# A change to a kernel

A Trainium2 kernel in raw Bass. Each change is traced through the code before it is run; then its result is given, and at the end why.

## The inputs

From the reference program:

~~~python
D_MODEL = 1024
BATCH = 1
SEQ = 512
DEPTH = 2
DEC_BATCH = 8
DEC_SEQ = 1
PAST_LEN = 1024
PAGE_SIZE = 128
N_HEADS = 16
HEAD_DIM = 64
KV_HEADS_A = 4
KV_HEADS_B = 2
G_A = N_HEADS // KV_HEADS_A
G_B = N_HEADS // KV_HEADS_B
IDX_HEADS = 8
IDX_DIM = 64
TOPK_MAX = 256
WINDOW = 128
Q_BLOCK = 128
N_BUCKETS = 32
MAX_DISTANCE = 128
D_FF = 4 * D_MODEL
ALPHA = (2 * DEPTH) ** 0.25
BETA = (8 * DEPTH) ** -0.25
N_A_LAYERS = (DEPTH + 1) // 2
N_B_LAYERS = DEPTH // 2
LN_EPS = 1e-5
NEG = -1e30
ATTN_SCALE = HEAD_DIM ** -0.5
IDX_SCALE = IDX_HEADS ** -0.5 * IDX_DIM ** -0.5
A_SIZES = [N_HEADS * HEAD_DIM, KV_HEADS_A * HEAD_DIM, KV_HEADS_A * HEAD_DIM, IDX_HEADS * IDX_DIM, IDX_DIM, IDX_HEADS]
A_IN = sum(A_SIZES)
A_SPLIT_POINTS = [int(c) for c in np.cumsum(A_SIZES)[:-1]]
B_SIZES = [N_HEADS * HEAD_DIM, KV_HEADS_B * HEAD_DIM, KV_HEADS_B * HEAD_DIM]
B_IN = sum(B_SIZES)
B_SPLIT_POINTS = [int(c) for c in np.cumsum(B_SIZES)[:-1]]
~~~

The reference program's inputs, by name, type and shape:

~~~text
x_prompt: float32 [1, 512, 1024]
x_sample: float32 [8, 1, 1024]
cache_k: float32 [1, 80, 128, 4, 64]
cache_v: float32 [1, 80, 128, 4, 64]
cache_idx_k: float32 [1, 80, 128, 64]
state_win_k: float32 [1, 8, 128, 2, 64]
state_win_v: float32 [1, 8, 128, 2, 64]
page_table: int32 [8, 8]
rel_bias_table: float32 [32, 16]
a_w_in: float32 [1, 1024, 2120]
a_w_out: float32 [1, 1024, 1024]
a_idx_ln_g: float32 [1, 64]
a_idx_ln_b: float32 [1, 64]
b_w_in: float32 [1, 1024, 1280]
b_w_out: float32 [1, 1024, 1024]
b_sink: float32 [1, 16]
ln1_g: float32 [2, 1024]
ln1_b: float32 [2, 1024]
ln2_g: float32 [2, 1024]
ln2_b: float32 [2, 1024]
mlp_w1: float32 [2, 1024, 4096]
mlp_w2: float32 [2, 4096, 1024]
~~~

## The kernel

This version passes the check below. Parts that the changes do not touch are left out, as marked.

~~~python
from contextlib import ExitStack
import math
import numpy as np
import concourse.bass as bass
from concourse import mybir
F32 = mybir.dt.float32
F32R = mybir.dt.float32r
I32 = mybir.dt.int32
ALU = mybir.AluOpType
ACT = mybir.ActivationFunctionType
AXX = mybir.AxisListType.X
P = 128
D = 1024
KT = D // P
SEQ, DB = 512, 8
TOK = SEQ + DB
TG = TOK // 2
NH, HD = 16, 64
PAST, PAGE = 1024, 128
NPG = PAST // PAGE
POOL_PAGES = 80
IDXH = 8
TOPK_P, TOPK_S = 128, 256
# ... lines 24 to 26 left out
TAKEN = -3.0e38
EPS = 1e-5
QSCALE = HD ** -0.5
ISCALE = IDXH ** -0.5 * HD ** -0.5
QT = SEQ // P
NATW = HD + IDXH + 256
PAIRS = NH // 2
A_IN, A_OUT, MLP0, B_IN, B_OUT, MLP1, U_END = 0, 14, 22, 86, 96, 104, 168
CHUNKS = 4
# ... lines 36 to 55 stand in the diff
    return p, p + 8
class Turns:
    def __init__(self, blocks):
        self.steps = []
        for t in range(QT):
# ... lines 61 to 77 left out
C_ID, C_ONE, C_CAUS, C_WIN, C_WD, C_BLK, C_END = 0, 128, 256, 384, 640, 704, 832
# ... lines 79 to 105 left out
def program(nc, io):
    with ExitStack() as ctx:
        words = [0]
        base = nc.sbuf_base
        usable = nc.sbuf_usable_end
        def place(name, shape, dt=F32, at=None):
            n = int(np.prod(shape[1:]))
            if at is None:
                at = words[0]
                words[0] += (n + 7) // 8 * 8
            off = (base + 31) // 32 * 32 + 4 * at
            assert off + 4 * n <= usable, (name, off + 4 * n, usable)
            return nc.alloc_sbuf_tensor_at(name, shape, dt, offset=off)
        def sem(name):
            return ctx.enter_context(nc.semaphore(name))
        UQ = place("UQ", [P, 14, TOK])
# ... lines 122 to 127 stand in the diff
        KVR = place("KVR", [P, 3, NPG, 256], at=xw)
        BT = place("BT", [P, NH, 512], at=xw + 16640)
        KVB = place("KVB", [P, 4, NPG, 256], at=xw + 16640)
        VNEW = place("VNEW", [1, DB, 256], at=xw + 3 * 2048)
        hw = words[0]
        HH = place("HH", [P, KT, TOK], F32R)
        HL = place("HL", [P, KT, TOK], F32R)
        IK = place("IK", [P, 4, 1025], at=hw)
        SR = place("SR", [HD, 1025], at=hw + 4104)
        ORD = place("ORD", [P, 1025], at=hw + 4104)
# ... lines 138 to 150 stand in the diff
        rw = words[0]
        RL = place("RL", [P, TOK])
        S32 = place("S32", [P, TOK])
        PTD = place("PTD", [P, NPG, P], at=rw)
        NAT = place("NAT", [P, 5, NATW])
        kw = words[0]
# ... lines 157 to 161 left out
        WN = place("WN", [P, KT, NATW])
        SC = place("SC", [P, 3, 512], at=ww)
        RS = place("RS", [P, 2, 512], at=ww + 1536)
        VW = place("VW", [P, DB, P], at=ww)
# ... lines 166 to 173 left out
        CST = place("CST", [P, C_END])
# ... lines 175 to 179 left out
        LNP = place("LNP", [P, 4, 2, KT])
# ... lines 181 to 183 left out
        WB = place("WB", [HD, P])
# ... lines 185 to 191 left out
        KST = place("KST", [P, 5, 6])
        KMV = place("KMV", [P, 5, 2])
# ... lines 194 to 196 left out
        NMX = place("NMX", [P, 3, 8])
        SM = place("SM", [P, 3, 8])
        SKE = place("SKE", [P, 3, 8])
        DST = place("DST", [P, 4])
        PNEW = place("PNEW", [1, P])
# ... lines 202 to 212 left out
        PS = ctx.enter_context(nc.psum_tensor("PS", [P, 8, 512], F32))
        PSF = PS[:].rearrange("p a b -> p (a b)")
        bskew = nc.dram_tensor("bias_skewed", [P, NH, SKEW], F32, kind="Internal").ap()
        bseq = nc.dram_tensor("bias_seq", [16, 640], F32, kind="Internal").ap()
        x_in = [sem(f"x_in{q}") for q in range(4)]
        cst_in = sem("cst_in")
# ... lines 219 to 226 stand in the diff
        outs = sem("outs")
        hi_done = sem("hi_done")
        lo_pool, lo_dve = sem("lo_pool"), sem("lo_dve")
        unit_done = sem("unit_done")
        ev_act, ev_dve = sem("ev_act"), sem("ev_dve")
        relu_done = sem("relu_done")
        hh_done, hl_done = sem("hh_done"), sem("hl_done")
        x_hi, x_lo = sem("x_hi"), sem("x_lo")
        nat_mm, nat_ev = sem("nat_mm"), sem("nat_ev")
# ... lines 236 to 240 left out
        ds_mm, ds_relu, ds_sum = sem("ds_mm"), sem("ds_relu"), sem("ds_sum")
# ... lines 242 to 246 left out
        kv_used = sem("kv_used")
        dl_mm, d_mx, d_exp, d_p = sem("dl_mm"), sem("d_mx"), sem("d_exp"), sem("d_p")
        dt_mm, dt_ev, do_mm, do_hi, do_lo = (sem("dt_mm"), sem("dt_ev"), sem("do_mm"),
# ... lines 250 to 256 stand in the diff
        q_ev, sq_done, sqs_done = sem("q_ev"), sem("sq_done"), sem("sqs_done")
        stat_mm, dsq, var_d, std_d = sem("stat_mm"), sem("dsq"), sem("var_d"), sem("std_d")
# ... lines 259 to 263 left out
        vt_mm, vt_ev = sem("vt_mm"), sem("vt_ev")
        own = sem("own")
# ... lines 266 to 294 stand in the diff
        def quad_banks(j):
            return PS[:, j:j + 5:4, 0:TG]
# ... lines 297 to 299 left out
        def _(sp):
            def load_unit(u, slot):
# ... lines 302 to 310 stand in the diff
                sp.dma_start(WN[:, k, :], io["wn"][:, k, :]).then_inc(x_in[q], 16)
                sp.dma_start(X32[:, k, :], io["xT"][:, k, :]).then_inc(x_in[q], 16)
            for dst, src in ((CST[:], io["cst"]), (CH[:], io["csth"][:, 640:]),
                             (CHS[:], io["csth"][:, 0:640]), (TAB[:], io["table"]),
                             (TREP[:], io["trep"]), (LNP[:], io["lnp"]), (IGB[:], io["igb"]),
                             (SNK[:], io["snk"]), (SND[:], io["snd"]), (HSF[:], io["hst"])):
                sp.dma_start(dst, src).then_inc(cst_in, 16)
            load_unit(0, 0)
            load_unit(1, 1)
            sp.wait_ge(pt_in, 16)
            with sp.Fori(4 - IDX_SP, 4) as c:
                for pg in range(NPG):
# ... lines 323 to 351 stand in the diff
                    load_unit(i * 2 + s, s)
            for g in range(2):
                for q in range(4):
                    sp.wait_ge(x_new, 24 + 4 * g + q + 1)
                    sp.wait_ge(x_odd, 24 + 4 * g + q + 1)
                    k, c = slice(2 * q, 2 * q + 2), slice(TG * g, TG * g + TG)
                    sp.dma_start(io["yT"][:, k, c], X32[:, k, c]).then_inc(outs, 16)
            sp.wait_ge(outs, 16 * (9 + 8))
        @block.gpsimd
        def _(pool):
            nc.gpsimd.memset(NAT[:, 4, :], 0.0).then_inc(z_nat, 1)
            nc.gpsimd.memset(QB[:], 0.0).then_inc(z_qb, 1)
            pool.wait_ge(pt_in, 16)
            for half in range(2):
                with pool.Fori(0, 4 - half * IDX_SP) as c:
                    for pg in range(NPG):
                        load_index_page(pool, half, c, pg, idx_in)
            def low_part(u, slot):
# ... lines 370 to 400 stand in the diff
                                        CST[:, C_WIN:C_WIN + 2 * P], ALU.add
                                        ).then_inc(bwin, 1)
            pool.wait_ge(unit_done, B_IN)
            pool.dma_start(KW[:, :, 0:P], io["swk"]).then_inc(win_in, 16)
# ... lines 405 to 407 left out
            nc.gpsimd.memset(QB[:, 0:DB * 144], 0.0).then_inc(z_qb, 1)
# ... lines 409 to 413 left out
        def _(pe):
            def unit(u, slot, hi, lo, waits=None):
                for k in range(KT):
                    if waits and k in waits:
                        waits[k]()
                    for w, parts in ((WHI, (hi, lo)), (WLO, (hi,))):
                        for x in parts:
                            for g in range(2):
                                mm = pe.matmul(PS[:, 2 * slot + g, 0:TG], w[:, slot, k, :],
                                               x[:, k, TG * g:TG * g + TG],
                                               start=(k == 0 and w is WHI and x is hi),
# ... lines 425 to 435 stand in the diff
                elif u < POOL_LO[1]:
                    pe.wait_ge(lo_pool, u + 1 - POOL_LO[0])
                else:
                    pe.wait_ge(lo_dve, u + 1 - LO_SKIP)
            def part(bank, slot, k, g, hi, lo, done=None):
                for w, parts in ((slot_hi[slot], (hi, lo)), (slot_lo[slot], (hi,))):
                    for x in parts:
                        mm = pe.matmul(PS[:, bank, 0:TG], w[:, k, :],
# ... lines 444 to 446 left out
                if k == KT - 1 and done is not None:
                    mm.then_inc(done, 1)
            def first_mean(n, ev):
                pe.wait_ge(ev_dve, ev + 1)
                for g in range(2):
                    mm = pe.matmul(PS[:, 4 + g, 0:TG], ones, YA[:, 0, TG * g:TG * g + TG],
                                   start=True, stop=True)
                mm.then_inc(mp_mm, 1)
# ... lines 455 to 639 left out
            for u in range(STATIC_UNITS):
                if u == 2:
# ... lines 642 to 649 left out
                    pe.transpose(PS[0:HD, 6, 0:DB], WD[:], CST[0:DB, 0:DB]).then_inc(kit_mm, 1)
# ... lines 651 to 653 left out
                if u == 6:
                    for n, (c0, c1) in enumerate(spans):
                        pe.wait_ge(ds_relu, n + 1)
                        mm = pe.matmul(PSF[:, 2048 + c0:2048 + c1], WB[:], SR[:, c0:c1],
                                       start=True, stop=True)
                    mm.then_inc(ds_sum, 1)
                wait_lo(u)
                if u >= 2:
# ... lines 662 to 690 stand in the diff
                             PD[:, k * P:(k + 1) * P], ident)
# ... lines 692 to 721 stand in the diff
            first_quad(1, B_IN, 64)
            def input_units(i0, i1):
                with pe.Fori(i0, i1) as i:
                    for s in range(2):
                        pe.wait_ge(lo_dve, i * 2 + (B_IN + s + 1 - LO_SKIP))
                        pe.wait_ge(ev_act, i * 2 + (A_OUT + s - 1))
                        unit(None, s, XH, XL)
            for s in range(2):
                wait_lo(B_IN + 4 + s)
                pe.wait_ge(ev_act, A_OUT + 2 + 2 * s)
                unit(None, s, XH, XL)
            pe.wait_ge(ev_act, A_OUT + 2)
            for t in range(QT):
                pe.transpose(PS[:, 4, t * P:(t + 1) * P], UQ[:, 5, t * P:(t + 1) * P], ident)
            pe.transpose(PS[0:DB, 5, 0:P], UQ[:, 5, SEQ:TOK], ident).then_inc(vt_mm, 1)
            input_units(3, 5)
            pe.wait_ge(ev_act, A_OUT + 10)
            pe.wait_ge(vt_ev, 5)
            def sample_b(i):
                if i == -1:
# ... lines 742 to 744 left out
                    for b in range(DB):
                        mm = pe.matmul(PS[:, 6, 0:P], QB[:, b * P:(b + 1) * P],
# ... lines 747 to 766 left out
        def _(act):
            def high_part(u, slot, static=True):
                if isinstance(u, int):
                    act.wait_ge(raw_in[slot], 16 * (u // 2 + 1))
                    if u >= 2:
                        act.wait_ge(unit_done, u - 1)
                nc.scalar.activation(WHI[:, slot], WRAW[:, slot], ACT.Copy).then_inc(hi_done, 1)
            def banks(slot):
                return PS[:, 2 * slot:2 * slot + 2, 0:TG]
# ... lines 776 to 913 left out
            def prompt_attention(tn, sink, between=None):
                n0 = tn.n0
                def exps(i):
                    t, p, pairs, lo, hi = tn.steps[i]
                    act.wait_ge(smx, n0 + i + 1)
                    for j, (e, g, at) in enumerate(tn.heads_at(i)):
                        x = PB[:, i % 3, at:at + (hi - lo) * P]
                        ins = nc.scalar.activation(x, x, ACT.Exp, bias=NMX[:, i % 3, j:j + 1],
                                                   accum_out=SM[:, i % 3, j:j + 1])
                    if sink:
                        x = SKE[:, i % 3, 0:2 * pairs]
                        ins = nc.scalar.activation(x, x, ACT.Exp)
                    ins.then_inc(pexp, 1)
                def turned(i):
                    t, p, pairs, lo, hi = tn.steps[i]
                    w = pairs * (hi - lo) * P
                    act.wait_ge(pt_mm, n0 + i + 1)
                    if i >= 2:
                        act.wait_ge(o_mm, n0 + i - 1)
                    nc.scalar.activation(
                        PTB[:, i % 2, :].rearrange("p (e w) -> p e w", e=2)[:, :, 0:w],
                        PS[:, 4:6, 0:w], ACT.Copy).then_inc(pt_ev, 1)
                def out_high(i):
                    t, p, pairs, lo, hi = tn.steps[i]
                    act.wait_ge(o_mm, n0 + i + 1)
                    nc.scalar.activation(
                        XH[:, p:p + pairs, t * P:(t + 1) * P],
                        PS[:, 6 + i % 2, 0:pairs * P].rearrange("p (g q) -> p g q", q=P),
                        ACT.Copy).then_inc(o_hi, 1)
                exps(0)
                exps(1)
                if between:
                    between(-1)
                for i in range(tn.N + 1):
                    if i < tn.N:
                        turned(i)
                    if i + 2 < tn.N:
                        exps(i + 2)
                    if between:
                        between(i)
                    if i >= 1:
                        out_high(i - 1)
# ... lines 956 to 974 left out
            for u in range(STATIC_UNITS):
# ... lines 976 to 987 left out
                if u == 6:
                    act.wait_ge(ds_sum, 1)
                    nc.scalar.activation(DS[:], PSF[:, 2048:2048 + 1025], ACT.Copy,
                                         scale=float(ISCALE)).then_inc(ds_ev, 1)
                    act.dma_start(ORD[:], io["ord"]).then_inc(ord_in, 16)
                act.wait_ge(unit_done, u + 1)
                high_part(u + 2, u % 2)
                if u < 6:
                    nc.scalar.activation(UQ[:, u, :].rearrange("p (g t) -> p g t", g=2),
                                         banks(u % 2), ACT.Copy).then_inc(ev_act, 1)
                else:
                    nc.scalar.activation(UQ[:, u, :].rearrange("p (g t) -> p g t", g=2),
                                         banks(u % 2), ACT.Copy, scale=QSCALE
                                         ).then_inc(ev_act, 1)
                if u == 2:
                    act.wait_ge(kit_mm, 1)
                    nc.scalar.activation(KIT[:, 0:512], PS[:, 4, :], ACT.Copy
                                         ).then_inc(kit_ev, 1)
                    nc.scalar.activation(KIT[:, 512:520], PS[:, 5, 0:DB], ACT.Copy
                                         ).then_inc(kit_ev, 1)
                    nc.scalar.activation(
# ... lines 1009 to 1031 stand in the diff
            act.wait_ge(kid, 1)
            act.dma_start(io["kip"], KID[:, 0:QT, 0, :]).then_inc(outs, 16)
# ... lines 1034 to 1039 stand in the diff
            act.wait_ge(dt_mm, 1)
# ... lines 1041 to 1060 stand in the diff
                act.wait_ge(unit_done, B_IN + j + 1)
                nc.scalar.activation(UQ[:, 4 + j, :].rearrange("p (g t) -> p g t", g=2),
                                     quad_banks(j), ACT.Copy,
                                     scale=QSCALE if j >= 2 else 1.0).then_inc(ev_act, 1)
            def query_units(i0, i1):
                with act.Fori(i0, i1) as i:
                    for s in range(2):
                        act.wait_ge(unit_done, i * 2 + (B_IN + s + 1))
                        nc.scalar.activation(
                            UQ[:, bass.ds(i * 2 + (4 + s), 1), :].rearrange(
                                "p o (g t) -> p (o g) t", g=2),
                            banks(s), ACT.Copy, scale=QSCALE).then_inc(ev_act, 1)
# ... lines 1073 to 1079 left out
            nc.scalar.activation(NAT[0:DB, 4, 0:P], PS[0:DB, 5, 0:P], ACT.Copy).then_inc(vt_ev, 1)
# ... lines 1081 to 1111 left out
        def _(dve):
# ... lines 1113 to 1118 left out
            def low_part(u, slot):
                if isinstance(u, int):
                    dve.wait_ge(hi_done, u + 1)
                V.tensor_tensor(WLO[:, slot], WRAW[:, slot], WHI[:, slot].bitcast(F32),
                                ALU.subtract).then_inc(lo_dve, 1)
            def banks(slot):
                return PS[:, 2 * slot:2 * slot + 2, 0:TG]
# ... lines 1126 to 1178 left out
            def last_units(n, b, ev, residual, nxt):
# ... lines 1180 to 1255 left out
                def x_low(g, q):
                    if last:
                        return
                    c = slice(TG * g, TG * g + TG)
                    k = slice(2 * q, 2 * q + 2)
                    dve.wait_ge(x_hi, 8 * n + 4 * g + q + 2)
# ... lines 1262 to 1267 stand in the diff
                                           scalar=float(ALPHA), in1=banks(0), op0=ALU.mult,
                                           op1=ALU.add).then_inc(ev_dve, 1)
                else:
                    V.tensor_tensor(halves(YA[:, 0, :]), halves(YA[:, 0, :]), banks(0), ALU.add
# ... lines 1272 to 1360 left out
            def prompt_attention(tn, sink, between=None):
                n0 = tn.n0
                def softmax_in(i):
                    t, p, pairs, lo, hi = tn.steps[i]
                    w = (hi - lo) * P
# ... lines 1366 to 1373 stand in the diff
                        add = BT[:, h, off:off + w]
                        lg = 1024 * (i % 2) + at
                        ins = V.tensor_tensor_reduce(out=PB[:, i % 3, at:at + w],
                                                     in0=PSF[:, lg:lg + w], in1=add,
                                                     scale=1.0, scalar=TAKEN,
# ... lines 1379 to 1485 left out
            for n, (t, h) in enumerate(items):
# ... lines 1487 to 1493 left out
                if h == 0:
                    ins = V.tensor_scalar(SC[:, t - 1, 0:w], RS[:, n % 2, 0:w], wi, None, ALU.mult)
                else:
                    ins = V.scalar_tensor_tensor(out=SC[:, t - 1, 0:w], in0=RS[:, n % 2, 0:w],
                                                 scalar=wi, in1=SC[:, t - 1, 0:w],
                                                 op0=ALU.mult, op1=ALU.add)
                ins.then_inc(is_acc, 1)
# ... lines 1501 to 1508 left out
            left = [(t, i) for t in range(1, QT) for i in range(TOPK_P // 8)]
            def prompt_rounds(count):
                for _ in range(min(count, len(left))):
                    t, i = left.pop(0)
                    sc = SC[:, t - 1, 0:(t + 1) * P]
                    take_rounds(sc, P, 1)
                    if i == TOPK_P // 8 - 1:
                        to_mask(sc, MK[:, t, 0:(t + 1) * P]).then_inc(top_p, 1)
            def count_from(src, junk, r, threshold):
# ... lines 1518 to 1525 stand in the diff
            for r in range(DIGITS):
                if r:
                    after(V.tensor_tensor(TB[:, 1:2], TB[:, 0:1], HSB[:, r:r + 1], ALU.bitwise_xor))
                count_from(DS[:], MSK[:], r, TF[:, 1:2] if r else HSF[:, 0:1])
                prompt_rounds(1)
# ... lines 1531 to 1550 left out
            for i in range(STEPS):
# ... lines 1552 to 1559 left out
                                                 scalar=STEP[i], in1=TF[:, 0:1], op0=ALU.mult,
                                                 op1=ALU.add))
# ... lines 1562 to 1568 stand in the diff
            for gp in range(2):
                for e in range(2):
                    r = slice(HD * e, HD * e + HD)
                    o = gp * 136 + 4 * e
# ... lines 1573 to 1579 stand in the diff
                    after(V.tensor_tensor_reduce(out=PD[:], in0=logits, in1=MSK[:], scale=1.0,
# ... lines 1581 to 1587 left out
            def sample_normalise(n, probs, sink):
                dve.wait_ge(d_exp, n)
                if sink:
                    after(V.tensor_tensor(DST[:, 2:3], DST[:, 2:3], DST[:, 3:4], ALU.add))
# ... lines 1592 to 1608 stand in the diff
                with dve.Fori(i0, i1) as i:
                    for s in range(2):
                        dve.wait_ge(hi_done, i * 2 + (B_IN + s + 3))
                        low_part(None, s)
            low_parts(2, 3)
            dve.wait_ge(ev_act, A_OUT + 1)
# ... lines 1615 to 1618 left out
            dve.wait_ge(ev_act, A_OUT + 10)
            dve.wait_ge(z_qb, 3)
            qv = QB[:, 0:DB * 144].rearrange("p (b x) -> p b x", x=144)
            for e in range(2):
                r = slice(HD * e, HD * e + HD)
                ins = V.tensor_copy(qv[r, :, 8 * e:8 * e + 8],
                                    UQ[r, 6:14, SEQ:TOK].rearrange("p j b -> p b j"))
            ins.then_inc(qb_ready, 1)
            dve.wait_ge(bwin, NH)
# ... lines 1628 to 1704 left out
    io, feeds = {}, {}
    for n, v in arrays.items():
        feeds[n] = np.ascontiguousarray(v)
        io[n] = nc.dram_tensor(n, v.shape, mybir.dt.from_np(v.dtype), kind="ExternalInput").ap()
    for n, s in out_shapes.items():
        io[n] = nc.dram_tensor(n, s, F32, kind="ExternalOutput").ap()
# ... lines 1711 to 1722 left out
~~~

## The check

Each version is built for the chip and then run in the instruction-level simulator with its race detector on. The run must end, and the outputs must be finite and agree with the reference within bounds. A version can fail by a data race, a semaphore race, a deadlock, NaN or inf, wrong values, a read of memory that it has not written, or a refusal by the build. The simulator fills memory that was never written with NaN and refuses most reads of bytes that still belong to an earlier tile.

## Change 1, to the kernel above

~~~diff
--- before.py
+++ after.py
@@ -36,20 +36,26 @@
 SKEW = 768
 POOL_LO = (8, 16)
 LO_SKIP = POOL_LO[1] - POOL_LO[0]
-KV_PLACE = (0, 1, 2, 3, 7, 8, 4, 5, 6, 7, 8, 4, 5, 3, 6, 7)
+K_ORDER = (0, 2, 4, 6, 1, 3, 5, 7)
+KV_PLACE = (9, 10, 7, 8, 0, 1, 2, 3, 4, 5, 6, 9, 10, 7, 8, 11)
+PLACES = 12
+KV_SPLIT = ((8, 8), (8, 8), (8, 8), (0, 8), (8, 8), (8, 8), (0, 8), (0, 8),
+            (4, 6), (4, 6), (4, 6), (5, 7), (5, 7), (5, 7), (5, 7), (4, 6))
+V_ORDER = (8, 9, 10, 15, 11, 12, 13, 14)
 DIGITS, STEPS = 8, 3
 STEP = (128.0 / 2048, 8.0 / 2048, 1.0 / 2048)
-SLOT_OF = (0, 1, 2, 3, 4, 5, 6, 7, 9, 10, 11)
-SP_FROM = (0, 0, 8, 8, 8, 6) + 10 * (5,)
+SLOT_OF = (1, 2, 3, 4, 5, 6, 7, 8, 10, 11, 12)
 IDX_SP = 2
 LAST_SLOTS, FIRST_SLOTS = (2, 3, 0, 1), (4, 5, 2, 3)
-STATIC_UNITS = 12
+STATIC_UNITS = 14
+def kv_pages(n):
+    a, b = KV_SPLIT[n]
+    return (0, a), (a, b), (b, NPG)
 def kv_wait(n):
     mine = [m for m in range(n + 1) if KV_PLACE[m] == KV_PLACE[n]]
-    by_sp = sum(NPG - SP_FROM[m] for m in mine)
-    return KV_PLACE[n], 16 * (NPG * len(mine) - by_sp), 16 * by_sp
+    return [16 * sum(kv_pages(m)[q][1] - kv_pages(m)[q][0] for m in mine) for q in range(3)]
 def kv_before(n):
-    return max([m + 1 for m in range(n) if KV_PLACE[m] == KV_PLACE[n]], default=0)
+    return max([m // 4 * 4 + 4 for m in range(n) if KV_PLACE[m] == KV_PLACE[n]], default=0)
 def a_heads(p):
     return 8 * (p // 4) + p % 4, 8 * (p // 4) + p % 4 + 4
 def b_heads(p):
@@ -122,6 +128,7 @@
         YA = place("YA", [P, KT, TOK], at=6 * TOK)
         SEQS = place("SEQS", [16, 640], at=12 * TOK)
         X32 = place("X32", [P, KT, TOK])
+        KVX = place("KVX", [P, 2, NPG, 256], at=14 * TOK)
         xw = words[0]
         XH = place("XH", [P, KT, TOK], F32R)
         XL = place("XL", [P, KT, TOK], F32R)
@@ -138,13 +145,14 @@
         QB = place("QB", [P, 2176], at=hw + 4104 + 1032)
         PB = place("PB", [P, 3, 1024], at=hw)
         PTB = place("PTB", [P, 2, 1024], at=hw + 3072)
-        OV = place("OV", [NH, DB, 256], at=hw + 4104 + 1032)
+        OV = place("OV", [112, 2, 256], at=hw + 4104 + 1032)
         KVI = place("KVI", [P, 2, NPG, 256], at=hw)
         MK = place("MK", [P, QT, 512], F32R, at=0)
         PD = place("PD", [P, 1025], at=hw + 4096)
         PDW = place("PDW", [P, P], at=hw + 7344)
         KW = place("KW", [P, DB, 129], at=hw + 6304)
         words[0] = xw + 16640 + NH * 512
+        KVW = place("KVW", [P, NPG, 256], at=words[0])
         WRAW = place("WRAW", [P, 2, KT, P])
         WHI = place("WHI", [P, 2, KT, P], F32R)
         WLO = place("WLO", [P, 2, KT, P], F32R)
@@ -219,8 +227,10 @@
         pt_in = sem("pt_in")
         raw_in = [sem("raw_in0"), sem("raw_in1")]
         idx_in, idx_sp = sem("idx_in"), sem("idx_sp")
-        kv_pool = [sem(f"kv_pool{i}") for i in range(9)]
-        kv_sp = [sem(f"kv_sp{i}") for i in range(9)]
+        kv_sp = [sem(f"kv_sp{i}") for i in range(PLACES)]
+        kv_pool = [sem(f"kv_pool{i}") for i in range(PLACES)]
+        kv_act = [sem(f"kv_act{i}") for i in range(PLACES)]
+        x_back = sem("x_back")
         vnew_in = sem("vnew_in")
         toe_out, toe_skew, toe_in = sem("toe_out"), sem("toe_skew"), sem("toe_in")
         win_in, vwin_in = sem("win_in"), sem("vwin_in")
@@ -250,7 +260,7 @@
                                              sem("do_hi"), sem("do_lo"))
         qk_mm, smx, pexp, pnorm = sem("qk_mm"), sem("smx"), sem("pexp"), sem("pnorm")
         pt_mm, pt_ev, idr_ready = sem("pt_mm"), sem("pt_ev"), sem("idr_ready")
-        ov_mm, ov_ev = sem("ov_mm"), sem("ov_ev")
+        ov_ev = sem("ov_ev")
         o_mm, o_hi, o_lo = sem("o_mm"), sem("o_hi"), sem("o_lo")
         mp_mm, mp_ev, d0_done, pre_done = (sem("mp_mm"), sem("mp_ev"), sem("d0_done"),
                                            sem("pre_done"))
@@ -266,29 +276,33 @@
         own_p = sem("own_p")
         def kv_place(n):
             pl = KV_PLACE[n]
-            return KVB[:, pl] if pl < 4 else KVR[:, pl - 4] if pl < 7 else KVI[:, pl - 7]
+            return (KVB[:, pl] if pl < 4 else KVR[:, pl - 4] if pl < 7 else
+                    KVI[:, pl - 7] if pl < 9 else KVX[:, pl - 9] if pl < 11 else KVW[:])
         def load_page(eng, n, pg):
-            pl, b = KV_PLACE[n], n % DB
+            pl, b = KV_PLACE[n], K_ORDER[n] if n < DB else n - DB
+            done = kv_sp if eng is nc.sync else kv_pool if eng is nc.gpsimd else kv_act
             cache = io["cacheK"] if n < DB else io["cacheV"]
             dst = kv_place(n)[:, bass.ds(pg, 1), :]
             page = eng.value_load(PT[0:1, bass.ds(pg + b * NPG, 1)],
                                   min_val=0, max_val=POOL_PAGES - 1)
             eng.dma_start(dst.rearrange("p o n -> p (o n)"),
                           cache[bass.ds(page, 1), :, :].rearrange("o p n -> (o p) n")
-                          ).then_inc((kv_sp if eng is nc.sync else kv_pool)[pl], 16)
+                          ).then_inc(done[pl], 16)
         def load_index_page(eng, half, c, pg, done):
             page = eng.value_load(PT[0:1, bass.ds(c * 16 + (8 * half + pg), 1)],
                                   min_val=0, max_val=POOL_PAGES - 1)
             eng.dma_start(IK[HD * half:HD * half + HD, bass.ds(c, 1), pg * P:(pg + 1) * P],
                           io["cacheI"][bass.ds(page, 1), :, :].rearrange("o d k -> d o k")
                           ).then_inc(done, 16)
-        def wait_place(eng, n):
-            if n == 4:
-                eng.wait_ge(ds_sum, 1)
-            if n == 6:
-                eng.wait_ge(unit_done, A_OUT)
-            if kv_before(n):
-                eng.wait_ge(kv_used, kv_before(n))
+        def load_values(eng, q):
+            eng.wait_ge(unit_done, A_OUT)
+            for n in V_ORDER:
+                if n == 15:
+                    eng.wait_ge(lo_pool, LO_SKIP)
+                if kv_before(n):
+                    eng.wait_ge(kv_used, kv_before(n))
+                with eng.Fori(*kv_pages(n)[q]) as pg:
+                    load_page(eng, n, pg)
         turns_a = Turns(lambda t: (0, t + 1))
         turns_b = Turns(lambda t: (max(t - 1, 0), t + 1))
         turns_b.n0 = turns_a.N
@@ -302,9 +316,6 @@
                 sp.dma_start(WRAW[:, slot, :, :].rearrange("p k m -> p (k m)"),
                              io["wall"][bass.ds(u, 1), :, :].rearrange("o p n -> (o p) n")
                              ).then_inc(raw_in[slot], 16)
-            def load_bias(pl):
-                h = slice(4 * pl, 4 * pl + 4)
-                sp.dma_start(BT[:, h, :], bskew[:, h, 127:127 + 512]).then_inc(toe_in, 16)
             sp.dma_start(PT[:], io["pt"]).then_inc(pt_in, 16)
             for q in range(4):
                 k = slice(2 * q, 2 * q + 2)
@@ -323,29 +334,28 @@
                     load_index_page(sp, 1, c, pg, idx_sp)
             sp.wait_ge(seq_ev, 1)
             sp.dma_start(bseq, SEQS[:]).then_inc(toe_out, 16)
+            sp.wait_ge(nat_mm, 5)
+            sp.wait_ge(x_hi, 1)
+            sp.wait_ge(x_lo, 1)
             with sp.Fori(1, POOL_LO[0] // 2 + 1) as i:
                 for s in range(2):
                     sp.wait_ge(lo_dve, i * 2 + (s - 1))
                     load_unit(i * 2 + s, s)
-                for b in range(2):
-                    for q in range(2):
-                        load_page(sp, b, i * 2 + (q - 2))
-            with sp.Fori(POOL_LO[0] // 2 + 1, POOL_LO[1] // 2 + 1) as i:
+                    for n in ((4, 5), (0, 1))[s]:
+                        for q in range(2):
+                            load_page(sp, n, i * 2 + (q - 2))
+            sp.wait_ge(ds_mm, 3)
+            with sp.Fori(0, NPG) as pg:
+                load_page(sp, 2, pg)
+            with sp.Fori(POOL_LO[0] // 2 + 1, POOL_LO[1] // 2) as i:
                 for s in range(2):
                     sp.wait_ge(lo_pool, i * 2 + (s - 1 - POOL_LO[0]))
                     load_unit(i * 2 + s, s)
-            sp.wait_ge(ds_sum, 1)
-            for n in range(5, 2 * DB):
-                wait_place(sp, n)
-                with sp.Fori(SP_FROM[n], NPG) as pg:
-                    load_page(sp, n, pg)
-                if n == DB + 1:
-                    sp.wait_ge(toe_skew, 16 * 4)
-                    for pl in range(3):
-                        sp.wait_ge(kv_used, pl + 1)
-                        load_bias(pl)
-            sp.wait_ge(kv_used, KV_PLACE.index(3, 4) + 1)
-            load_bias(3)
+            load_values(sp, 0)
+            sp.wait_ge(kv_used, 2 * DB)
+            for s in range(2):
+                load_unit(POOL_LO[1] + s, s)
+            sp.dma_start(X32[:], io["xT"]).then_inc(x_back, 16)
             with sp.Fori(POOL_LO[1] // 2 + 1, U_END // 2) as i:
                 for s in range(2):
                     sp.wait_ge(lo_dve, i * 2 + (s - 1 - LO_SKIP))
@@ -370,31 +380,21 @@
                 pool.wait_ge(hi_done, u + 1)
                 nc.gpsimd.tensor_tensor(WLO[:, slot], WRAW[:, slot], WHI[:, slot].bitcast(F32),
                                         ALU.subtract).then_inc(lo_pool, 1)
-            for n in (2, 3):
+            for n in (6, 7):
                 with pool.Fori(0, NPG) as pg:
                     load_page(pool, n, pg)
             pool.wait_ge(ds_mm, 3)
             nc.gpsimd.memset(QB[:], 0.0).then_inc(z_qb, 1)
-            wait_place(pool, 4)
-            with pool.Fori(0, 4) as pg:
-                load_page(pool, 4, pg)
-            for u in range(POOL_LO[0], POOL_LO[0] + 2):
+            with pool.Fori(0, NPG) as pg:
+                load_page(pool, 3, pg)
+            for u in range(*POOL_LO):
                 low_part(u, u % 2)
-                for q in range(2):
-                    load_page(pool, 4, 4 + 2 * (u % 2) + q)
-            with pool.Fori(POOL_LO[0] // 2 + 1, POOL_LO[1] // 2) as i:
-                for s in range(2):
-                    low_part(i * 2 + s, s)
-                    load_page(pool, 5, i * 2 + (s - POOL_LO[0] - 2))
-            for n in range(6, 2 * DB):
-                wait_place(pool, n)
-                with pool.Fori(0, SP_FROM[n]) as pg:
-                    load_page(pool, n, pg)
-                if n == DB - 1:
-                    pool.wait_ge(nat_ev, 5)
-                    for b in range(DB):
-                        pool.dma_start(VNEW[0:1, b, :], NAT[b:b + 1, 4, HD + IDXH:NATW]
-                                       ).then_inc(vnew_in, 16)
+            pool.wait_ge(nat_ev, 5)
+            pool.wait_ge(unit_done, A_OUT)
+            for b in range(DB):
+                pool.dma_start(VNEW[0:1, b, :], NAT[b:b + 1, 4, HD + IDXH:NATW]
+                               ).then_inc(vnew_in, 16)
+            load_values(pool, 1)
             pool.wait_ge(ev_dve, 16)
             for h in range(NH):
                 nc.gpsimd.tensor_tensor(BT[:, h, 256:512], BT[:, h, 256:512],
@@ -425,11 +425,14 @@
                                                stop=(k == KT - 1 and w is WLO))
                 mm.then_inc(unit_done, 1)
             def wait_kv(n):
-                pl, by_pool, by_sp = kv_wait(n)
+                pl = KV_PLACE[n]
+                by_sp, by_pool, by_act = kv_wait(n)
+                if by_sp:
+                    pe.wait_ge(kv_sp[pl], by_sp)
                 if by_pool:
                     pe.wait_ge(kv_pool[pl], by_pool)
-                if by_sp:
-                    pe.wait_ge(kv_sp[pl], by_sp)
+                if by_act:
+                    pe.wait_ge(kv_act[pl], by_act)
             def wait_lo(u):
                 if u < POOL_LO[0]:
                     pe.wait_ge(lo_dve, u + 1)
@@ -662,29 +665,33 @@
                     pe.wait_ge(ev_act, u - 1)
                 slot = 2 * (u - 6)
                 unit(u, u % 2, XH, XL, {0: lambda: digit(slot), 4: lambda: digit(slot + 1)})
-            with pe.Fori(STATIC_UNITS // 2, A_OUT // 2) as i:
-                for s in range(2):
-                    pe.wait_ge(lo_pool, i * 2 + (s + 1 - POOL_LO[0]))
-                    pe.wait_ge(ev_act, i * 2 + (s - 1))
-                    unit(None, s, XH, XL)
             pe.wait_ge(ev_act, A_OUT)
             pe.wait_ge(qb_ready, 1)
             pe.wait_ge(is_relu, len(items))
             for c0, c1 in spans:
                 pe.matmul(PSF[:, c0:c1], TREP[:], ohd[:, c0:c1], start=True, stop=False)
-            for b in range(DB):
-                wait_kv(b)
+            for quad in (range(0, 4), range(4, 8)):
+                for n in quad:
+                    wait_kv(n)
                 for gp in range(2):
-                    end = b == DB - 1 and gp == 1
-                    q = QB[:, (2 * b + gp) * P:(2 * b + gp + 1) * P]
-                    for half in range(2):
-                        mm = pe.matmul(PSF[:, 512 * half:512 * half + 512], q,
-                                       kv_place(b)[:, 4 * half:4 * half + 4, gp * P:(gp + 1) * P],
-                                       start=False, stop=end)
-                    last = pe.matmul(PSF[:, 1024:1025], q, UQ[:, 4 + gp, SEQ + b:SEQ + b + 1],
-                                     start=False, stop=end)
-                mm.then_inc(kv_used, 1)
-            last.then_inc(dl_mm, 1)
+                    end = quad[0] == 4 and gp == 1
+                    for c0 in (0, 512, 1024):
+                        for n in quad:
+                            b = K_ORDER[n]
+                            r = slice(32 * (b // 2), 32 * (b // 2) + 32)
+                            q = QB[:, (2 * b + gp) * P + r.start:(2 * b + gp) * P + r.stop]
+                            if c0 < 1024:
+                                mm = pe.matmul(PSF[r, c0:c0 + 512], q,
+                                               kv_place(n)[:, c0 // P:c0 // P + 4,
+                                                           gp * P:(gp + 1) * P],
+                                               start=False, stop=end)
+                                if gp == 1 and c0 == 512:
+                                    mm.then_inc(kv_used, 1)
+                            else:
+                                mm = pe.matmul(PSF[r, 1024:1025], q,
+                                               UQ[:, 4 + gp, SEQ + b:SEQ + b + 1],
+                                               start=False, stop=end)
+            mm.then_inc(dl_mm, 1)
             pe.wait_ge(d_p, 1)
             for k in range(NPG):
                 pe.transpose(PS[:, 4 + k // 4, (k % 4) * P:(k % 4 + 1) * P],
@@ -692,30 +699,37 @@
             pe.transpose(PS[0:1, 6, 0:P], PD[:, 1024:1025], ident).then_inc(dt_mm, 1)
             pe.wait_ge(dt_ev, 1)
             pe.wait_ge(vnew_in, 16 * DB)
+            def sample_out(b):
+                return PS[32 * (b % 4):32 * (b % 4) + NH, 4 + b // 4, 0:256]
             for b in range(DB):
-                n = DB + b
-                wait_kv(n)
-                o = PSF[0:NH, 2048 + 256 * b:2048 + 256 * b + 256]
-                rows = slice(NH * b, NH * b + NH)
+                pe.matmul(sample_out(b), PNEW[0:1, NH * b:NH * b + NH], VNEW[0:1, b, :],
+                          start=True, stop=False)
+            for quad in (range(0, 4), range(4, 8)):
+                for b in quad:
+                    wait_kv(DB + b)
                 for k in range(NPG):
-                    mm = pe.matmul(o, PTD[:, k, rows], kv_place(n)[:, k, :], start=(k == 0),
-                                   stop=False)
-                mm.then_inc(kv_used, 1)
-                pe.matmul(o, PNEW[0:1, rows], VNEW[0:1, b, :], start=False, stop=True
-                          ).then_inc(ov_mm, 1)
-            for b in range(DB):
-                pe.wait_ge(ov_ev, b // 2 + 1)
-                for gp in range(2):
-                    c = (2 * b + gp) * NH
-                    mm = pe.transpose(PS[:, 0, c:c + NH], OV[:, b, gp * P:(gp + 1) * P],
-                                      CST[0:NH, 0:NH])
-            mm.then_inc(do_mm, 1)
-            pe.wait_ge(do_lo, 1)
+                    for b in quad:
+                        mm = pe.matmul(sample_out(b), PTD[:, k, NH * b:NH * b + NH],
+                                       kv_place(DB + b)[:, k, :], start=False,
+                                       stop=(k == NPG - 1))
+                        if k == NPG - 1:
+                            mm.then_inc(kv_used, 1)
             pe.wait_ge(idr_ready, 1)
+            def sample_a(i):
+                if i == -1:
+                    for q in range(2):
+                        pe.wait_ge(ov_ev, q + 1)
+                        for gp in range(2):
+                            o = 256 * q + 128 * gp
+                            mm = pe.transpose(PS[:, 7, o:o + 112], OV[:, q, gp * P:(gp + 1) * P],
+                                              CST[0:112, 0:112])
+                    mm.then_inc(do_mm, 1)
+                if i == 2:
+                    pe.wait_ge(do_lo, 1)
             prompt_attention(turns_a, lambda p: 4 + p // 4,
                              lambda kb, p, e: NAT[:, kb, 72 + HD * (2 * (p // 4) + e):
                                                   72 + HD * (2 * (p // 4) + e) + HD],
-                             masked=True)
+                             sample_a, masked=True)
             pe.wait_ge(o_lo, turns_a.N)
             last_units(0, A_OUT, XH, XL, 0)
             mlp(0, MLP0, 8)
@@ -1009,23 +1023,15 @@
                         WB[:].rearrange("p (b h) -> p b h", b=DB),
                         PS[0:HD, 6, 0:DB].rearrange("p (b o) -> p b o", o=1).broadcast_to(
                             [HD, DB, NH]), ACT.Copy).then_inc(wb_ev, 1)
-                if u >= STATIC_UNITS - 4:
-                    if u == STATIC_UNITS - 4:
+                if 8 <= u < 12:
+                    if u == 8:
                         act.wait_ge(toe_out, 16)
-                    i0 = 32 * (u - STATIC_UNITS + 4)
+                    i0 = 32 * (u - 8)
                     act.dma_start(bass.AP(tensor=bskew.tensor, offset=i0 * (NH * SKEW + 1),
                                           ap=[[NH * SKEW + 1, 32], [SKEW, NH], [1, 640]]),
                                   bass.AP(tensor=bseq.tensor, offset=0,
                                           ap=[[0, 32], [640, NH], [1, 640]])
                                   ).then_inc(toe_skew, 16)
-            def query_evac(i, s):
-                nc.scalar.activation(
-                    UQ[:, bass.ds(i * 2 + s, 1), :].rearrange("p o (g t) -> p (o g) t", g=2),
-                    banks(s), ACT.Copy, scale=QSCALE).then_inc(ev_act, 1)
-            for s in range(2):
-                act.wait_ge(unit_done, A_OUT - 2 + s + 1)
-                query_evac(A_OUT // 2 - 1, s)
-                high_part(A_OUT + s, s)
             act.wait_ge(nat_ev, 5)
             act.dma_start(io["vp"], NAT[:, 0:QT, HD + IDXH:NATW]).then_inc(outs, 16)
             act.dma_start(io["vs"], NAT[0:DB, 4, HD + IDXH:NATW]).then_inc(outs, 16)
@@ -1034,6 +1040,11 @@
             act.dma_start(io["kis"], KID[0:DB, 4, 0, :]).then_inc(outs, 16)
             act.wait_ge(ev_act, 6)
             act.dma_start(io["kT"], UQ[:, 4:6, :]).then_inc(outs, 16)
+            load_values(act, 2)
+            def load_bias(t):
+                c = 384 - P * t
+                act.dma_start(BT[:, :, c:c + P], bskew[:, :, 127 + c:127 + c + P]
+                              ).then_inc(toe_in, 16)
             act.wait_ge(d_mx, 1)
             nc.scalar.activation(PD[:], PD[:], ACT.Exp, bias=DST[:, 1:2],
                                  accum_out=DST[:, 2:3]).then_inc(d_exp, 1)
@@ -1041,20 +1052,29 @@
             nc.scalar.activation(PTD[:].rearrange("p k r -> p (k r)"), PSF[:, 2048:2048 + 1024],
                                  ACT.Copy)
             nc.scalar.activation(PNEW[:], PS[0:1, 6, 0:P], ACT.Copy).then_inc(dt_ev, 1)
-            for q in range(4):
-                act.wait_ge(ov_mm, 2 * q + 2)
-                nc.scalar.activation(OV[:, 2 * q:2 * q + 2, :].rearrange("p b n -> p (b n)"),
-                                     PS[0:NH, 4 + q, :], ACT.Copy).then_inc(ov_ev, 1)
-            act.wait_ge(do_mm, 1)
-            for gp in range(2):
-                for e in range(2):
-                    r = slice(HD * e, HD * e + HD)
-                    src = PS[r, 0, 0:2 * P].rearrange("p (b g j) -> p g j b", b=DB, g=2)
-                    h = 8 * gp + 4 * e
-                    ins = nc.scalar.activation(XH[r, 4 * gp:4 * gp + 4, SEQ:TOK],
-                                               src[:, gp, h:h + 4, :], ACT.Copy)
-            ins.then_inc(do_hi, 1)
-            prompt_attention(turns_a, False)
+            act.wait_ge(toe_skew, 16 * 4)
+            act.wait_ge(kv_used, DB)
+            for t in range(QT):
+                load_bias(t)
+            for q in range(2):
+                act.wait_ge(kv_used, DB + 4 * q + 4)
+                nc.scalar.activation(OV[:, q, :], PS[0:112, 4 + q, 0:256], ACT.Copy
+                                     ).then_inc(ov_ev, 1)
+            def sample_a(i):
+                if i == -1:
+                    act.wait_ge(do_mm, 1)
+                    for gp in range(2):
+                        for e in range(2):
+                            r = slice(HD * e, HD * e + HD)
+                            src = PS[r, 7, :].rearrange("p (q g s y) -> p g y q s", q=2, g=2,
+                                                        s=4)
+                            h = 8 * gp + 4 * e
+                            ins = nc.scalar.activation(
+                                XH[r, 4 * gp:4 * gp + 4, SEQ:TOK].rearrange(
+                                    "p m (q s) -> p m q s", q=2), src[:, gp, h:h + 4, :, :],
+                                ACT.Copy)
+                    ins.then_inc(do_hi, 1)
+            prompt_attention(turns_a, False, sample_a)
             last_units(0, A_OUT, 0, MLP0)
             mlp(0, MLP0, 8, B_IN)
             for j in range(4):
@@ -1262,6 +1282,8 @@
                     V.tensor_tensor(XL[:, k, c], X32[:, k, c], XH[:, k, c].bitcast(F32),
                                     ALU.subtract).then_inc(x_lo, 1)
                 whole = slice(0, TOK)
+                if n == 0:
+                    dve.wait_ge(x_back, 16)
                 dve.wait_ge(unit_done, b + 1)
                 if residual:
                     V.scalar_tensor_tensor(out=halves(YA[:, 0, :]), in0=halves(X32[:, 0, :]),
@@ -1366,8 +1388,8 @@
                     dve.wait_ge(qk_mm, n0 + i + 1)
                     if i >= 3:
                         dve.wait_ge(pt_mm, n0 + i - 2)
-                    if not sink and i == 0:
-                        dve.wait_ge(toe_in, 64)
+                    if not sink:
+                        dve.wait_ge(toe_in, 16 * (t + 1))
                     for j, (e, g, at) in enumerate(tn.heads_at(i)):
                         off = 384 - t * P + lo * P
                         h = b_heads(p + g)[e] if sink else a_heads(p + g)[e]
@@ -1518,8 +1540,7 @@
                 after(V.tensor_scalar(junk, src, threshold, None, ALU.is_ge, ALU.add,
                                       accum_out=CNT[:]))
                 V.tensor_scalar(IND[:], CNT[:], TOPK_S - 0.5, None, ALU.is_ge).then_inc(r_ind, 1)
-            prompt_rounds(16)
-            prompt_rounds(4)
+            prompt_rounds(14)
             low_part(7, 1)
             prompt_rounds(2)
             dve.wait_ge(ds_ev, 1)
@@ -1562,7 +1583,7 @@
                 else:
                     after(V.tensor_scalar(TF[:, 0:1], PS[:, 7, r:r + 1], STEP[0], None, ALU.mult))
             after(V.tensor_scalar(MSK[:], MSK[:], TF[:, 0:1], NEG, ALU.is_lt, ALU.mult))
-            prompt_rounds(5)
+            prompt_rounds(8)
             dve.wait_ge(ev_act, A_OUT)
             dve.wait_ge(z_qb, 2)
             qv = QB[:].rearrange("p (b x) -> p b x", x=272)
@@ -1573,7 +1594,7 @@
                     src = UQ[r, 6 + 4 * gp:10 + 4 * gp, SEQ:TOK].rearrange("p j b -> p b j")
                     ins = V.tensor_copy(qv[r, :, o:o + 4], src)
             ins.then_inc(qb_ready, 1)
-            prompt_rounds(len(left))
+            prompt_rounds(5)
             def sample_max(n, logits, sink):
                 dve.wait_ge(dl_mm, n)
                 if n == 1:
@@ -1592,17 +1613,26 @@
                 after(V.reciprocal(DST[:, 2:3], DST[:, 2:3]))
                 V.tensor_scalar(probs, probs, DST[:, 2:3], None, ALU.mult).then_inc(d_p, 1)
             sample_max(1, PSF[:, 0:1025], False)
+            prompt_rounds(1)
             sample_normalise(1, PD[:], False)
-            dve.wait_ge(do_hi, 1)
-            for gp in range(2):
-                for e in range(2):
-                    r = slice(HD * e, HD * e + HD)
-                    src = PS[r, 0, 0:2 * P].rearrange("p (b g j) -> p g j b", b=DB, g=2)
-                    m, h = slice(4 * gp, 4 * gp + 4), 8 * gp + 4 * e
-                    ins = V.tensor_tensor(XL[r, m, SEQ:TOK], src[:, gp, h:h + 4, :],
-                                          XH[r, m, SEQ:TOK].bitcast(F32), ALU.subtract)
-            ins.then_inc(do_lo, 1)
-            prompt_attention(turns_a, False)
+            prompt_rounds(len(left))
+            def sample_a(i):
+                if i == -1:
+                    dve.wait_ge(do_hi, 1)
+                    for gp in range(2):
+                        for e in range(2):
+                            r = slice(HD * e, HD * e + HD)
+                            src = PS[r, 7, :].rearrange("p (q g s y) -> p g y q s", q=2, g=2,
+                                                        s=4)
+                            m, h = slice(4 * gp, 4 * gp + 4), 8 * gp + 4 * e
+                            def turned(ap):
+                                return ap.rearrange("p m (q s) -> p m q s", q=2)
+                            ins = V.tensor_tensor(turned(XL[r, m, SEQ:TOK]),
+                                                  src[:, gp, h:h + 4, :, :],
+                                                  turned(XH[r, m, SEQ:TOK].bitcast(F32)),
+                                                  ALU.subtract)
+                    ins.then_inc(do_lo, 1)
+            prompt_attention(turns_a, False, sample_a)
             last_units(0, A_OUT, 0, True, MLP0)
             mlp(1, MLP0, 8, B_IN)
             def low_parts(i0, i1):
~~~

### Trace

1. The diff hunk by hunk.
- Constants: `K_ORDER`, `KV_PLACE` with 12 places, `KV_SPLIT`, `V_ORDER`, `SLOT_OF` moved by one, `STATIC_UNITS` 14; `kv_pages`, `kv_wait`, `kv_before`.
- SBUF: `KVX` over `X32`, `OV` `[112, 2, 256]`, `KVW` at the start of `WRAW`.
- Semaphores: `kv_sp`, `kv_pool` and `kv_act` per place, `x_back`; `ov_mm` goes.
- Helpers: `kv_place`, `load_page`, `load_values`.
- SP: new waits, K loads, V loads, reload of `X32`; `load_bias` leaves it.
- Pool: K n=6, 7, 3, low parts unrolled, `VNEW`, V loads.
- PE: `wait_kv`; logits in 32-row groups; sample output in banks 4 and 5; `sample_a` in bank 7.
- ACT: units 12 and 13 static, `load_values`, `load_bias(t)` four times on `toe_in`, `OV`, `sample_a`.
- DVE: `x_back` wait, `toe_in` wait by t, prompt rounds moved, `sample_a`.

2. Spaces. `UQ` takes 14·520 = 7280 words, and `KVX` at `14 * TOK` covers 4096 of the 4160 words of `X32`. `KVW` takes 2048 words, the size of `WRAW`. Neither advances `words[0]`, so no new space is used.

3. Does any load hit `X32` while it is live? n=0 and 1 go to places 9 and 10. SP first waits `nat_mm` 5, `x_hi` 1 and `x_lo` 1. DVE's `x_hi >= 8 * n + 4 * g + q + 2` starts at 2, so 1 is the initial split. `X32` returns after `kv_used` 16, and DVE waits `x_back` 16 before the residual. Closed by those waits; where `nat_mm` increments is left out.

4. Unit loads. `Fori(5, 8)` loads 10 to 15; the last, 15, waits `lo_pool` 14+1-1-8 = 6, the low part of 13, its slot's previous tenant. Unit 16 formerly waited `lo_pool` 7. SP now passes `lo_pool` 8 inside `load_values` at n == 15, and the low part waits `hi_done`, so `WRAW` is free for `KVW`. Units 16 and 17 come after `kv_used` 16, past V n=15. High parts of 14 and 15 come from `high_part(u + 2)` at u=12 and 13, replacing the removed block. Ordered.

5. Page counts. n=0: `(8, 8)`, SP 8 pages, wait 128 on `kv_sp[9]`. n=3: `(0, 8)`, Pool 8 on `kv_pool[8]`. n=11: place 9, `(5, 7)`, SP 8+5 = 13 pages, wait 208; Pool 2, 32; ACT 1, 16. n=14: place 8, SP 5, Pool 8+2 = 10, ACT 1. n=15: 4, 2, 2. Each wait is for the full sum of everything issued on that semaphore up to then. The second tenant waits `kv_used` 4, after PE's first wait passed. No partial count here.

6. Place reuse. `kv_used` counts at gp=1, c0=512, the last read of `kv_place(n)`; the 1024 column reads `UQ`. `kv_before(11)` = 0//4·4+4 = 4, the whole first quad. Places 7 and 8 lie in hw..hw+4096 over `IK`; both engines wait `ds_mm` 3. `SR` begins at hw+4104, outside. Places 4 to 6 lie on `XH`/`XL`, and `load_values` waits `unit_done` 14; so does `VNEW`.

7. Can ACT stall in `load_values` while PE needs it? PE reaches `kv_used` 4 after `ev_act` 14, which ACT has given, and `qb_ready` from DVE, after `ds_ev`. ACT's later work follows. `PT` on ACT: SP waited `pt_in` before unit 2's load, whose `raw_in` ACT waited on. No cycle in the printed lines.

8. Logits. b=5 gives r = 64..96 and `QB` columns (2b+gp)·128+64 to +96, holding row 16·5 = 80. `TREP` starts all 128 rows; each group's end comes in the second quad, gp=1. Output starts are 0, 32, 64, 96; the Trainium skill's tensor engine page allows those column tiles.

9. Sample output. b=0..3 are in bank 4, quadrants 0..3; b=4..7 in bank 5. Each `start=True` clears its own bank and quadrant only, as the PSUM page of the Trainium skill states for trn2. ACT copies rows 0:112 including rows 16..31, which these matmuls skip: the `PD` transposes wrote all 128 rows of banks 4 and 5, so those are finite. The bank 4 copy waits `kv_used` 12, when PE is in bank 5.

10. `sample_a`. Transposes put 112 columns at 256q+128gp in bank 7; the reader takes 32s+y with y below 16, at most 111. Token 4q+s matches `(q s)`. Bank 7 is next used by step 1's output; PE waits `do_lo` at i == 2, whose place against that output is in left-out lines.

11. Early softmax. `PB` at hw..hw+3072 covers places 7 and 8. DVE waits `qk_mm`, issued after the V matmuls on PE, which complete in program order. Closed.

12. Bias. ACT waits `toe_skew` 64 and `kv_used` 8, so `KVB` under `BT` is free, then runs `for t in range(QT): load_bias(t)`. Four DMAs, each `.then_inc(toe_in, 16)`, are issued with no wait between them. c = 384, 256, 128, 0. The old DVE line waited 64 once. The new one is `dve.wait_ge(toe_in, 16 * (t + 1))`.

13. Are the columns right? Step t with lo=0 and hi=t+1 reads 384-128t to 512, exactly loads 0 to t. The question is whether 16 means load 0 has landed. The DMA page of the Trainium skill says completion is not first in, first out per issuing engine, and that with two DMAs in flight on one semaphore a wait for 16·(k+1) can pass before DMA k lands, since later engine completions fill the count. Here at t=0 the wait for 16 can be met by, say, 10 increments of load 0 and 6 of load 1; t=1 (32) and t=2 (48) likewise.

14. Does anything else order it? At t=0 DVE also waits `qk_mm`, which has no link to `toe_in`, and ACT does not wait on `toe_in` between issues. The first `tensor_tensor_reduce` reads `BT` columns 384 to 512 behind the count of 16 alone. Only t=3, at 64, is full. Nothing closes this.

15. Weighing. Page counts, place reuse, row groups and PSUM regions hold in the printed lines. The partial waits on `toe_in` exist on every schedule, because the four DMAs are issued together; different increments can meet them, and a detector should report that before any value is compared. The bytes may in practice be right. The forecast is a semaphore race on `toe_in`, with the chance that the detector accepts DMAs of one issuing queue as ordered left as the route to a pass.

Verdict before the run: it fails with a semaphore race (chance of passing: 30 in 100).

### Result

The version failed with a semaphore race.

~~~text
SemaphoreRace: DVE (I-10276) waits for semaphore $150 toe_in >= 16, which can be met by Activation (I-8492) (incremented it to 16) and also by Activation (I-8495) (incremented it to 64): on hardware the wait may pass after either.
~~~

## Trying a fix

Steps 12 to 14 found this. The ACT loop `for t in range(QT): load_bias(t)` raises toe_in from 0 to 64 with no wait between loads; DVE's `16 * (t + 1)` asks for 16 at t=0. A repair must give each load its own count, without stalling ACT.

~~~diff
--- before.py
+++ after.py
@@ -230,8 +230,9 @@
         kv_sp = [sem(f"kv_sp{i}") for i in range(PLACES)]
         kv_pool = [sem(f"kv_pool{i}") for i in range(PLACES)]
-        kv_act = [sem(f"kv_act{i}") for i in range(PLACES)]
+        kv_act = {i: sem(f"kv_act{i}") for i in range(4, PLACES)}
         x_back = sem("x_back")
         vnew_in = sem("vnew_in")
-        toe_out, toe_skew, toe_in = sem("toe_out"), sem("toe_skew"), sem("toe_in")
+        toe_out, toe_skew = sem("toe_out"), sem("toe_skew")
+        toe_in = [sem(f"toe_in{t}") for t in range(QT)]
         win_in, vwin_in = sem("win_in"), sem("vwin_in")
         outs = sem("outs")
@@ -1045,5 +1046,5 @@
                 c = 384 - P * t
                 act.dma_start(BT[:, :, c:c + P], bskew[:, :, 127 + c:127 + c + P]
-                              ).then_inc(toe_in, 16)
+                              ).then_inc(toe_in[t], 16)
             act.wait_ge(d_mx, 1)
             nc.scalar.activation(PD[:], PD[:], ACT.Exp, bias=DST[:, 1:2],
@@ -1390,5 +1391,6 @@
                         dve.wait_ge(pt_mm, n0 + i - 2)
                     if not sink:
-                        dve.wait_ge(toe_in, 16 * (t + 1))
+                        for c in range(t + 1):
+                            dve.wait_ge(toe_in[c], 16)
                     for j, (e, g, at) in enumerate(tn.heads_at(i)):
                         off = 384 - t * P + lo * P
~~~

Each toe_in semaphore now belongs to one load, so 16 is its full count, and step t waits for loads 0 to t. Three semaphores are added; four of kv_act go, since places 0 to 3 have no ACT pages, so the total does not grow. Likely no left-out line uses toe_in. A second fault may still show, above all in bank 7, where the place of the do_lo wait is left out. Chance of passing: 73 in 100.

The patched version passed the check.

The run bears out the patch: no race is left on `toe_in`, and no second fault shows. It is a cure and keeps the four column loads in flight together. A count for each load is not the only repair, though the text before the patch says that it must be: one wait for the full 64 on the shared semaphore before step 0 would also remove the race, but step 0 would then wait for all four loads. Step t repeats waits for earlier loads, which adds no order beyond what `16 * (t + 1)` was meant to give. The `kv_act` hunk has no part in the cure, and no run tested it alone. The patched version was not run on a chip.

## Why change 1 failed

The deciding rule is the one that step 13 takes from the DMA page: with several DMAs in flight together on one semaphore, a count short of their full sum does not show that any given one of them has landed.

Before the change the first step of `prompt_attention` waited for 64, the sum of all four bias loads, so sharing one semaphore did no harm. The change kept the sharing and asked for parts of the sum.

By that page a chip could read `BT` columns before they land; not run.

The trace in hindsight. Steps 12 to 14 decided it, and they hold.

Step 11 is inexact in its extent: `PB`, 3072 words, covers place 7 and only the first half of place 8, and `PTB` at hw+3072 covers the rest. ACT writes `PTB` after `pt_mm`, which PE also gives after the V matmuls, so that step's conclusion stands.

Steps 3, 7 and 10 rested in part on left-out lines. The patched version keeps the place, row-group and bank-7 code, so the simulator raises no objection to them on its schedule.

To carry over. When one wait for all of several DMAs is split into a wait per DMA, check whether the DMAs still share a semaphore while in flight; a partial count then proves no particular transfer has landed.
